# A change to a kernel

A Trainium2 kernel in raw Bass. Each change is traced through the code before it is run; then its result is given, and at the end why.

## The inputs

From the reference program:

~~~python
D_MODEL = 1024
BATCH = 1
SEQ = 256
DEPTH = 1
FOURIER_GROUPS = 4
FOURIER_GROUP_DIM = 128
D_FOURIER = FOURIER_GROUPS * FOURIER_GROUP_DIM
D_CONV = D_MODEL
CONV_WIDTH = 3
N_BRANCHES = 2
D_IN_PROJ = D_FOURIER + 3 * D_CONV + N_BRANCHES * D_MODEL
N_EXPERTS = 16
EC_CAPACITY = 2
D_EXPERT = 2048
N_MOD = 6
RMS_EPS = 1e-6
HEAD_DIM = 64
NSA_HEADS = 8
NSA_KV_GROUPS = 2
NSA_HPG = NSA_HEADS // NSA_KV_GROUPS
NSA_WIDTH = NSA_HEADS * HEAD_DIM
NSA_KV_WIDTH = NSA_KV_GROUPS * HEAD_DIM
CMP_LEN = 32
CMP_STRIDE = 16
CMP_HIDDEN = 2 * HEAD_DIM
SLC_BLOCK = 64
SLC_TOPN = 16
WINDOW = 512
MOBA_HEADS = 8
MOBA_WIDTH = MOBA_HEADS * HEAD_DIM
MOBA_BLOCK = 256
MOBA_TOPK = 3
TOTAL_HEADS = NSA_HEADS + MOBA_HEADS
Q_CHUNK = 32
COL_WIDTHS = (NSA_WIDTH, 6 * NSA_KV_WIDTH, 3 * NSA_HEADS, NSA_WIDTH, 3 * MOBA_WIDTH, MOBA_WIDTH, 2 * D_MODEL)
IN_COLS = NSA_WIDTH + 6 * NSA_KV_WIDTH + 3 * NSA_HEADS + NSA_WIDTH + 3 * MOBA_WIDTH + MOBA_WIDTH + 2 * D_MODEL
DEPTH_3 = 2
def setup_inputs(seed=0):
    out = dict(first_inputs(seed))
    for name, value in second_inputs(seed + 1).items():
        if name != "x":
            out[name + "_2"] = value
    for name, value in third_inputs(seed + 2).items():
        if name != "x":
            out[name + "_3"] = value
    return out
def setup_inputs(seed=0):
    import zlib
    import numpy as np
    out = dict(_drawn_inputs(seed))
    spreads = {}
    factors = {'g_norm_mix': 3.807,
     'b_gate': 8.0,
     'g_norm_moe': 5.534,
     'b_router': 8.0,
     'cmp_pe_k_2': 8.0,
     'na_rpb_3': 6.211,
     'diff_lambda_3': 6.296,
     'diff_subln_3': 2.78,
     'mla_q_norm_3': 8.0,
     'mla_kv_norm_3': 8.0}
    for name, (base, spread) in spreads.items():
        noise = np.random.default_rng([zlib.crc32(name.encode()), seed]).standard_normal(out[name].shape)
        drawn = base * np.exp(spread * noise) if base else spread * noise
        out[name] = __import__('jax').numpy.asarray(drawn.astype(out[name].dtype))
    for name, factor in factors.items():
        out[name] = (out[name] * factor).astype(out[name].dtype)
    return out
~~~

## The kernel

This version passes the check below. Parts that the changes do not touch are left out, as marked.

~~~python
import math
from contextlib import ExitStack
import numpy as np
import concourse.bass as bass
from concourse import mybir
ALU = mybir.AluOpType
ACT = mybir.ActivationFunctionType
AX_X = mybir.AxisListType.X
F32 = mybir.dt.float32
F32R = mybir.dt.float32r
P = 128
T = 256
TT = T // P
D = 1024
KT = D // P
EPS = 1e-6
NE = 16
CAP = 2 * T // NE
# ... lines 19 to 23 left out
NHEAD = 16
HD = 64
NCMP = (T - 32) // 16 + 1
# ... lines 27 to 33 stand in the diff
NA_SPAN = T // GRID_W
REL = 2 * T
NAREL = 2 * GRID_W
def t5_bucket(rel):
    nb, exact = 16, 8
    side = np.where(rel > 0, nb, 0)
    n = np.abs(rel)
    q = np.maximum(n, 1).astype(np.float32) / np.float32(exact)
    large = exact + (np.log(q) / np.float32(math.log(1024 / exact)) * np.float32(nb - exact)).astype(np.int32)
    return side + np.where(n < exact, n, np.minimum(large, nb - 1))
def build_constants():
    c = {}
    tok = np.arange(T)
    c["ident"] = np.eye(P)
    c["ones"] = np.ones((P, P))
    q, k = tok[:, None], tok[None, :]
    causal = np.where(q >= k, (q - k).astype(np.float64), BIG)
    c["dist"] = np.concatenate([causal[:P, :P], causal[P:, :]], axis=1)
    end = np.arange(16) * 16 + 31
    dc = np.where((q >= end[None, :]) & (np.arange(16)[None, :] < NCMP), (q - end[None, :]).astype(np.float64), BIG)
    c["cmpdist"] = dc.reshape(TT, P, 16).transpose(1, 0, 2).reshape(P, 32)
    c["cmpvalid"] = (tok >= 31).astype(np.float64).reshape(TT, P).T
    col = np.arange(GRID_W)
    start = np.clip(col - NA_COLS // 2, 0, GRID_W - NA_COLS)
    out = ~((col[None, :] >= start[:, None]) & (col[None, :] < start[:, None] + NA_COLS))
    c["nawin"] = np.tile(np.where(out, BIG, 0.0), (2, NA_SPAN))
    half = 16
    freq = np.float32(10000.0) ** (-np.arange(half, dtype=np.float32) / np.float32(half))
# ... lines 62 to 67 stand in the diff
    mult = sum(((np.abs(rel) <= w // 2) & (rel % d == 0)).astype(np.int64) for w, d in NDIL)
    add = np.zeros((P, REL))
    add[4:8] = np.where(mult > 0, -np.log(np.maximum(mult, 1)), BIG)
    names = list(c)
    kept = np.concatenate([c[n] for n in names], axis=1).astype(np.float32)
    at, pos = {}, 0
    for n in names:
        at[n] = (pos, c[n].shape[1])
        pos += c[n].shape[1]
    a = 2 * np.pi * (np.outer(tok, tok) % T) / T
    s = 1.0 / math.sqrt(T * P)
# ... lines 79 to 88 stand in the diff
    return [f"{prefix}{i}" for i in range(n)]
# ... lines 90 to 96 stand in the diff
          + ["wa0", "wa1", "wb0", "wb1", "wa2", "wa3", "wb2", "wb3"] + names("wo2_", 4))
AT = {n: i for i, n in enumerate(PIECES)}
LP = (names("n4_", 4) + ["qa0", "ka0", "va0", "qb0", "kb0", "vb0", "vc0", "cq", "ckv", "kr", "qc0", "kc0", "cqT", "ckvT"]
# ... lines 100 to 191 left out
def program(nc, a, cst_at, out):
    with ExitStack() as ctx:
        def sb(name, cols, parts=P):
            return ctx.enter_context(nc.sbuf_tensor(name, [parts, cols], F32))[:, :]
        def sem(name):
            return ctx.enter_context(nc.semaphore(name))
        def dram(name, shape):
            return nc.dram_tensor(name, shape, F32, kind="Internal").ap()
        def twice(name, cols):
            with nc.sbuf_tensor(name, [P, cols], F32) as t:
                t = t[:, :]
            return t, ctx.enter_context(nc.sbuf_tensor(name + "_r", [P, cols], F32R))[:, :]
# ... lines 204 to 211 left out
        arena, arena_r = twice("arena", ARENA)
        psum = ctx.enter_context(nc.psum_tensor("psum", [P, 8, 512], F32))[:, :, :]
        def K(name):
            o, n = cst_at[name]
            return cst[:, o:o + n]
        def R(at, kt, c=2):
            return arena_r[:, at:at + c * kt * T].rearrange("p (c k t) -> p c k t", c=c, k=kt)
        ident, ones = K("ident"), K("ones")
        class Place:
            def __init__(self, at):
                self.at = at
            def __call__(self, n):
                self.at += n
                assert self.at <= ARENA, self.at
# ... lines 226 to 233 stand in the diff
        v_at = pl.at
        vT = pl(KT * T).rearrange("p (k t) -> p k t", k=KT)
        cv = pl(KT * (T + 2)).rearrange("p (k t) -> p k t", k=KT)
        b_at = pl.at
        bT = pl(KT * T).rearrange("p (k t) -> p k t", k=KT)
        convH, convL = R(v_at, KT, 1)[:, 0], R(b_at, KT, 1)[:, 0]
        ga_at = pl.at
        gaT = pl(KT * T).rearrange("p (k t) -> p k t", k=KT)
        gbT = pl(KT * T).rearrange("p (k t) -> p k t", k=KT)
        Bcs = gbT.rearrange("p (g h) t -> p g (h t)", g=4)
        fmR = R(pl.at, 4)
        pl(2 * 4 * T)
        dfts = pl(TT * 2 * T).rearrange("p (k n) -> p k n", k=TT)
        dftg = pl(2 * P).rearrange("p (c n) -> p c n", c=2)
        vrow = pl(2 * P).rearrange("p (c n) -> p c n", c=2)
# ... lines 249 to 254 stand in the diff
        lamraw = early(LAYERS * P).rearrange("p (l n) -> p l n", l=LAYERS)
        lamprod = early(LAYERS * 2 * 32).rearrange("p (l c n) -> p l c n", l=LAYERS, c=2)
        assert early.at <= ga_at + KT * T
# ... lines 258 to 286 stand in the diff
        qaT = p2(4 * T).rearrange("p (k t) -> p k t", k=4)
        ksT = p2(2 * T).rearrange("p (g t) -> p g t", g=2)
        kwT = p2(2 * T).rearrange("p (g t) -> p g t", g=2)
        yR = R(3 * D, KT)
# ... lines 291 to 314 left out
        p3.at = 3 * D
# ... lines 316 to 336 left out
        p3.at = act_end
        t5b = p3(8 * TT * T).rearrange("p (h t n) -> p h t n", h=8, t=TT)
        pj.at = p3.at
        sbuf3 = pj(4 * T).rearrange("p (b n) -> p b n", b=4)
        silu = [sbuf3[:, 2 * b:2 * b + 2, :].rearrange("p b n -> p (b n)") for b in range(2)]
        def small(n, _p=[0]):
            _p[0] += n
            assert _p[0] <= 512
            return stat[:, _p[0] - n:_p[0]]
        neghalf = small(2)
# ... lines 347 to 352 stand in the diff
        lamneg = small(LAYERS)
        lamsum = small(4)
        lamexp = small(4)
        subg = small(LAYERS * HD).rearrange("p (l n) -> p l n", l=LAYERS)
        hstat = small(16)
        hrstd = small(8)
        halfs = small(8)
        subl = small(HD)
# ... lines 361 to 370 left out
        e_unit = sem("e_unit")
        w3_ready = [sem(f"w3_ready{i}") for i in range(RING)]
# ... lines 373 to 379 stand in the diff
        v_cols = sem("v_cols")
        c_act = sem("c_act")
        mod_mm = sem("mod_mm")
        mod_done = sem("mod_done")
        conv_done = sem("conv_done")
        z_done = sem("z_done")
# ... lines 386 to 391 stand in the diff
        g3_ready = sem("g3_ready")
        g3_free = [sem(f"g3_free{i}") for i in range(4)]
# ... lines 394 to 413 left out
        def chunk(blk, c):
            _, n, kt, width, c0, cols, at, _ = (CH1, CH2, CH3)[blk][c]
# ... lines 416 to 429 left out
        def piece(eng, i, l=None):
            if l is None:
                eng.wait_ge(g_ready, i + 1)
            else:
                eng.wait_ge(g3_ready, l * LPN + (i + 1))
        def bank_free(eng, i, l=None):
            if i >= 4:
                if l is None:
                    eng.wait_ge(g_free[i % 4], i // 4)
                else:
                    eng.wait_ge(g3_free[i % 4], l * (LPN // 4) + i // 4)
        def taken(eng, *idx, l=None):
            for i in sorted({i % 4: i for i in sorted(idx)}.values()):
                if l is None:
                    eng.wait_ge(g_free[i % 4], i // 4 + 1)
                else:
                    eng.wait_ge(g3_free[i % 4], l * (LPN // 4) + (i // 4 + 1))
        def G(i):
            return psum[:, i % 4, :]
# ... lines 449 to 495 left out
        def job3(j, l):
# ... lines 497 to 504 left out
            bias = nab[:, h, t, :] if kind == "na" else t5b[:, h + 4 * (kind == "dil"), t, :]
            return dict(q=qk[lo:lo + n, 4 * b + h // 2, qs], k=qk[lo:lo + n, 4 * b + 2 + h // 2, :], widths=[P] * TT,
                        bias=bias, v=[v3[:, b, i, h * HD:h * HD + HD] for i in range(TT)],
# ... lines 508 to 532 left out
        def _(sp):
            sp.dma_start(vrow[0:48, 0, :], a["b_ada"].rearrange("l (r n) -> (l r) n", n=P)).then_inc(in_vec, 16)
            for r0, n, t in ((48, 8, a["g_norm_mix"]), (56, 8, a["g_norm_moe"]), (64, 8, a["c"]),
                             (88, 8, None), (96, 16, a["b_gate"])):
                if t is not None:
                    sp.dma_start(vrow[r0:r0 + n, 0, :], t.rearrange("l (r n) -> (l r) n", n=P)).then_inc(in_vec, 16)
            sp.dma_start(vrow[72:96, 0, :], a["w_conv"].rearrange("l w (r n) -> (l w r) n", n=P)).then_inc(in_vec, 16)
            r0 = 0
            for t in ("norm_pre_2", "attn_norm_3", "ffn_norm_3", "mla_q_norm_3", "mla_kv_norm_3"):
                v = a[t].rearrange("l (r n) -> (l r) n", n=P)
                sp.dma_start(vrow[r0:r0 + v.shape[0], 1, :], v).then_inc(in_vec, 16)
                r0 += v.shape[0]
            for t in ("cmp_pe_k_2", "cmp_pe_v_2"):
                sp.dma_start(vrow[r0:r0 + 16, 1, :], a[t].rearrange("l (r c) d -> (l r) (c d)", c=2)).then_inc(in_vec, 16)
                r0 += 16
            sp.dma_start(t5tab[0:32, :], a["t5_table_3"]).then_inc(in_rel, 16)
            sp.dma_start(t5hot[0:32, :], a["c_rel"][0:32, 0:REL]).then_inc(in_rel, 16)
            sp.dma_start(diladd[0:8, :], a["c_rel"][0:8, REL:2 * REL]).then_inc(in_rel, 16)
            sp.dma_start(lamraw, a["diff_lambda_3"].rearrange("l c n -> l (c n)").partition_broadcast(P)).then_inc(in_lam, 16)
            sp.dma_start(subg, a["diff_subln_3"].partition_broadcast(P)).then_inc(in_lam, 16)
            sp.dma_start(cst, a["c_kept"]).then_inc(in_cst, 16)
            sp.dma_start(x, a["x"].rearrange("b (t p) d -> p (b t) d", p=P)).then_inc(in_x, 16)
            def unit(n, *moves):
                if n >= RING:
                    sp.wait_ge(g_ready, LAST[n - RING] + 1)
                for dst, src in moves:
                    sp.dma_start(dst, src).then_inc(w_ready[n % RING], 16)
            def cols(w, c0, n, kt=KT):
                return w.rearrange("l (k p) n -> p (l k) n", p=P)[:, 0:kt, c0:c0 + n]
            def dst(n, kt, c, at=0):
                return slot(n)[:, at:at + kt * c].rearrange("p (k c) -> p k c", k=kt)
            for i in range(12):
                n = UAT[f"ada{i}"]
                unit(n, (dst(n, KT, 512), cols(a["w_ada"], 512 * i, 512)))
                if i == 0:
                    sp.dma_start(gate_m, a["b_ada"][:, 2 * D:3 * D].partition_broadcast(P).squeeze(1)).then_inc(in_b1, 16)
# ... lines 569 to 575 stand in the diff
                unit(n, (dst(n, KT, 512), cols(a["w_in"], 512 * i, 512)))
            for i in range(2):
                n = UAT[f"wf{i}"]
# ... lines 579 to 586 left out
            def expert_unit(e, i):
# ... lines 588 to 594 left out
                sp.dma_start(d, src).then_inc(wm_ready[i % RINGM], 16)
            for i in [(N_MOE + j) % RING for j in range(RING)] + [RING]:
                prev = max(n for n in range(N_MOE) if n % RING == i) if i < RING else N_MOE - 1
                sp.wait_ge(g_ready, LAST[prev] + 1)
                expert_unit(0, i)
            with sp.Fori(0, NE - 1) as e:
                for i in range(RINGM, UPE):
                    sp.wait_ge(e_unit, e * UPE + (i - RINGM + 1))
                    expert_unit(e, i)
                for i in range(RINGM):
                    sp.wait_ge(e_unit, e * UPE + (i + RINGM + 1))
                    expert_unit(e + 1, i)
            for i in range(RINGM, UPE):
                sp.wait_ge(e_unit, (NE - 1) * UPE + (i - RINGM + 1))
                expert_unit(NE - 1, i)
            def unit2(name, *moves):
                n = U2AT[name]
                if n < RING:
                    sp.wait_ge(e_unit, (NE - 1) * UPE + RINGM + n + 1)
                else:
                    sp.wait_ge(g_ready, LAST2[n - RING] + 1)
                for d, src in moves:
                    sp.dma_start(d, src).then_inc(w2_ready[n % RING], 16)
# ... lines 618 to 639 left out
            for l in range(LAYERS):
                def unit3(name, *moves):
                    n = L3AT[name]
                    if n < RING and l == 0:
                        prev = max(m for m in LAST2 if m % RING == n)
                        sp.wait_ge(g_ready, LAST2[prev] + 1)
                    else:
                        m, ll = (n - RING, l) if n >= RING else (n + len(L3) - RING, l - 1)
                        if m in LAST3:
                            sp.wait_ge(g3_ready, ll * LPN + LAST3[m] + 1)
                        else:
                            sp.wait_ge(w3_dn, ll * 10 + 2 * (m - L3AT["dn0"]) + 2)
                    for d, src in moves:
                        sp.dma_start(d, src).then_inc(w3_ready[n % RING], 16)
# ... lines 654 to 663 left out
                if l == 0:
                    sp.wait_ge(x4_done, 1)
                    sp.wait_ge(rel_rep, 16)
                    for h in range(8):
                        for t in range(TT):
                            o = T - 1 - t * P
                            src = t5_rep[h, o:o + P * (REL - 1)].rearrange("(q w) -> q w", w=REL - 1)[:, 0:T]
                            sp.dma_start(t5b[:, h, t, :], src).then_inc(in_t5, 16)
# ... lines 672 to 679 left out
                for i in range(6):
                    kt = min(4, FT - 4 * i)
                    unit3(f"dn{i}", (dst3(L3AT[f"dn{i}"], kt, D), kcols(a["w_down_3"], 0, D, 4 * i, kt)))
            sp.wait_ge(y_out, 2)
            sp.dma_start(out.rearrange("b (t p) d -> p (b t) d", p=P), x).then_inc(s_out, 16)
            sp.wait_ge(s_out, 16)
        @block.gpsimd
        def _(pool):
            nc.gpsimd.memset(neghalf, -0.5).then_inc(consts_set, 1)
            nc.gpsimd.memset(csil.rearrange("p k n -> p (k n)"), 0.0).then_inc(consts_set, 1)
# ... lines 690 to 697 stand in the diff
                    pool.wait_ge(consts_set, 1)
                nc.gpsimd.tensor_tensor(rstd, rstd, neghalf, ALU.pow).then_inc(n_rstd, 1)
            rstd_of(0)
            pool.wait_ge(consts_set, 4)
# ... lines 702 to 710 left out
            pool.dma_start(na_rep.rearrange("r (q n) -> r q n", q=GRID_W),
                           na_row.unsqueeze(1).broadcast_to([56, GRID_W, NAREL])).then_inc(rel_na, 16)
            pool.wait_ge(rel_st, 16)
# ... lines 714 to 723 stand in the diff
            pool.dma_start(gbc, a["norm_post_2"].partition_broadcast(P).squeeze(1)).then_inc(in_post, 16)
            rstd_of(3)
# ... lines 726 to 737 left out
            def roots(dst_, src, widths, sq, ms, need, at):
# ... lines 739 to 742 left out
                pool.wait_ge(ms, at)
                n = widths[-1][1]
                return nc.gpsimd.tensor_tensor(dst_[:, 0:n], dst_[:, 0:n], halfs[:, 0:n], ALU.pow)
            for l in range(LAYERS):
                roots(rstd, ssq, [(0, 2, D)], n3_sq, n3_ms, l * 4 + 2, l * 2 + 1).then_inc(n3_rstd, 1)
# ... lines 748 to 752 left out
                roots(rstd, ssq, [(0, 2, D)], n3_sq, n3_ms, l * 4 + 4, l * 2 + 2).then_inc(n3_rstd, 1)
            pool.dma_start(gbc, a["final_norm_3"].unsqueeze(0).partition_broadcast(P).squeeze(1)).then_inc(in_fin, 16)
            roots(rstd, ssq, [(0, 2, D)], n3_sq, n3_ms, LAYERS * 4 + 2, LAYERS * 2 + 1).then_inc(n3_rstd, 1)
        @block.scalar
        def _(act):
            def squares(xn, src=x, sq=n_sq, done=None):
                for t in range(TT):
                    if done is not None:
                        act.wait_ge(done, t + 1)
                    nc.scalar.activation(xn[:, t, :], src[:, t, :], ACT.Square,
                                         accum_out=ssq[:, t:t + 1]).then_inc(sq, 1)
            act.wait_ge(v_cols, 1)
            act.wait_ge(consts_set, 2)
            nc.scalar.activation(csil[:, :, 0:1], vec1[:, 64:72].unsqueeze(2), ACT.Silu).then_inc(c_act, 1)
# ... lines 767 to 770 left out
            for u in range(12):
# ... lines 772 to 775 left out
                nc.scalar.copy(part[:, u % 2, :], G(i)).then_inc(g_free[i % 4], 1)
            high = High(act, 0)
            high.ahead(-1)
            for i in (AT["uf0"], AT["uf1"]):
# ... lines 780 to 782 left out
                nc.scalar.copy(uf[:, :, 256 * h:256 * h + 256],
                               G(i).rearrange("p (t n) -> p t n", t=TT)).then_inc(g_free[i % 4], 1)
            for g in range(4):
                i = AT[f"dfta{g}"]
                piece(act, i)
                nc.scalar.copy(Bcs[:, g, :], G(i)).then_inc(g_free[i % 4], 1)
            for nm, dstT in (("v", vT), ("b", bT)):
                for h in range(4):
# ... lines 791 to 793 left out
                    nc.scalar.copy(dstT[:, 2 * h:2 * h + 2, :],
                                   G(i).rearrange("p (k t) -> p k t", k=2)).then_inc(g_free[i % 4], 1)
            for h in range(4):
                high.ahead(C1AT[f"c{h}"])
            for b, (nm, dstT) in enumerate((("ga", gaT), ("gb", gbT))):
                for h in range(4):
                    i = AT[f"{nm}{h}"]
                    high.ahead(C1AT[f"{nm}{h}"])
                    piece(act, i)
                    for m in range(2):
                        k = 2 * h + m
                        o = nc.scalar.activation(dstT[:, k, :], G(i)[:, m * T:m * T + T], ACT.Sigmoid,
                                                 bias=vec1[:, 96 + 8 * b + k:97 + 8 * b + k])
                    o.then_inc(g_free[i % 4], 1)
# ... lines 808 to 826 stand in the diff
                nc.scalar.copy(hT.rearrange("p s n -> p (s n)"), psum[:, 3, :]).then_inc(e_hT, 1)
                act.wait_ge(e_unit, e * UPE + UPE)
                nc.scalar.copy(ysb, psum[:, 2, 0:T]).then_inc(e_y, 1)
# ... lines 830 to 832 left out
            squares(xn2, done=x2_done)
            high.ahead(-1)
            squares(xn3, done=x3_done)
            def take(name, d, func=ACT.Copy, scale=1.0, src=None, l=None):
# ... lines 837 to 840 left out
                return nc.scalar.activation(d, src, func, scale=scale).then_inc(free[i % 4], 1)
# ... lines 842 to 861 left out
            def exp_of(j, J, mins, exps, base=0, sbuf=sbuf):
# ... lines 863 to 865 left out
                nc.scalar.activation(sbuf[:, b, 0:nk], sbuf[:, b, 0:nk], ACT.Exp, bias=jmin[:, b:b + 1], scale=-1.0,
                                     accum_out=jsum[:, b:b + 1]).then_inc(exps, 1)
            def probs_of(j, J, turned, used, probs, base=0, pbuf=pbuf):
# ... lines 869 to 874 left out
                nc.scalar.copy(d, psum[0:w[0], 6, 0:len(w) * P]).then_inc(probs, 1)
# ... lines 876 to 910 left out
            Q = {"qa0": (0, -SC), "ka0": (2, 1.0), "qb0": (4, -((HD // 2) ** -0.5)), "kb0": (6, 1.0), "qc0": (8, -SC),
                 "kc0": (10, 1.0)}
            with act.Fori(0, LAYERS) as l:
# ... lines 914 to 917 left out
                for kind, n in PLAN3:
# ... lines 919 to 926 left out
                    if n in Q:
                        at, sc = Q[n]
# ... lines 929 to 935 left out
                    elif n == "kr":
                        take(n, krn, src=lambda g: two(g[:, 0:64]), l=l)
                        nc.scalar.drain()
                        for t in range(TT):
                            nc.scalar.activation(cqT[:, t, :], cqn[:, t, :], ACT.Square,
                                                 accum_out=hstat[:, t:t + 1]).then_inc(h_sq, 1)
                            nc.scalar.activation(ckvT[:, 0, t * P:t * P + P], ckvn[:, t, :], ACT.Square,
                                                 accum_out=hstat[:, 2 + t:3 + t]).then_inc(h_sq, 1)
# ... lines 944 to 976 left out
        def _(pe):
            def mm(o, l, r, s=True, e=True):
                return nc.tensor.matmul(o, l, r, start=s, stop=e)
# ... lines 980 to 983 left out
            def rows(i, w, kt, c0, width, xs, l=None):
                bank_free(pe, i, l)
                for t in range(TT):
                    for k in range(kt):
                        o = mm(G(i)[:, t * width:(t + 1) * width], xs[:, k, t * P:t * P + P], w[:, k, c0:c0 + width],
                               k == 0, k == kt - 1)
                return ready(o, l)
# ... lines 991 to 1041 left out
            mm(psum[0:8, 7, :], t5tab[0:32, :], t5hot[0:32, :]).then_inc(v_used, 1)
            pe.wait_ge(rel_src, 1)
            pe.wait_ge(c_act, 1)
            def mod_second(u):
# ... lines 1046 to 1050 left out
                else:
# ... lines 1052 to 1054 left out
                    mm(psum[:, 6 + r % 2, :], ones, part[:, u % 2, :]).then_inc(mod_mm, 1)
            for u in range(12):
# ... lines 1057 to 1063 left out
                o.then_inc(g_ready, 1)
# ... lines 1065 to 1070 left out
            pe.wait_ge(n_xn, 1)
# ... lines 1072 to 1076 left out
            for g in range(4):
# ... lines 1078 to 1081 left out
                o.then_inc(g_ready, 1)
            for h in range(2):
# ... lines 1084 to 1090 left out
                o.then_inc(g_ready, 1)
# ... lines 1092 to 1100 left out
            for h in range(4):
                rows3(AT[f"wo{h}"], 0, f"wo{h}", xs, counted=z_done if h == 0 else None)
# ... lines 1103 to 1118 stand in the diff
            for t in range(TT):
# ... lines 1120 to 1151 stand in the diff
                    w = slot(i, RINGM).rearrange("p (k c) -> p k c", k=2)
                    for k in range(2):
                        kk = 2 * (i % 4) + k
                        for j in range(4):
                            o = mm(psum[32 * j:32 * j + 32, i // 4, :], xeT[:, kk, :], w[:, k, 512 * j:512 * j + 512],
# ... lines 1157 to 1179 left out
            pe.wait_ge(n_xn, 3)
# ... lines 1181 to 1200 left out
            o.then_inc(g_ready, 1)
# ... lines 1202 to 1206 left out
            mm(G(i)[:, 0:2 * NCMP], w[:, 0:P], hk[:, 0, 0:2 * NCMP]).then_inc(g_ready, 1)
# ... lines 1208 to 1211 left out
            o.then_inc(g_ready, 1)
# ... lines 1213 to 1216 left out
            def turn(j, J, x_, p_, t_, base=0, sbuf=sbuf):
# ... lines 1218 to 1220 left out
                at = 0
# ... lines 1222 to 1361 left out
        def _(dve):
# ... lines 1363 to 1370 left out
            def modulated(first, A, B, l=None, whole=None):
                for h in range(4):
                    i = first + h
                    piece(dve, i, l)
                    d = temp(h) if whole is None else whole[:, 2 * h:2 * h + 2, :]
                    for m in range(2):
                        k = 2 * h + m
                        if B is None:
                            o = v.tensor_scalar(d[:, m, :], G(i)[:, m * T:m * T + T], A[:, k:k + 1], None, ALU.mult)
                        else:
                            o = v.tensor_scalar(d[:, m, :], G(i)[:, m * T:m * T + T], A[:, k:k + 1], B[:, k:k + 1],
                                                ALU.mult, ALU.add)
                    if whole is None:
                        v.drain()
                        o = parts(d, xs, slice(2 * h, 2 * h + 2))
                    o.then_inc((g_free if l is None else g3_free)[i % 4], 1)
# ... lines 1387 to 1434 left out
            for h in range(2):
                i = AT[f"dftb{h}"]
                piece(dve, i)
                parts(pair(G(i)), (fmR[:, 0], fmR[:, 1]), slice(2 * h, 2 * h + 2)).then_inc(g_free[i % 4], 1)
# ... lines 1439 to 1441 left out
            for h in range(4):
# ... lines 1443 to 1445 left out
                if h == 0:
                    taken(dve, *[AT[f"v{j}"] for j in range(4)])
                    taken(dve, *[AT[f"b{j}"] for j in range(4)])
                    dve.wait_ge(consts_set, 3)
                v.tensor_tensor(cv[:, 2 * h:2 * h + 2, 1:T + 1], pair(G(i)), vT[:, 2 * h:2 * h + 2, :],
                                ALU.mult).then_inc(g_free[i % 4], 1)
# ... lines 1452 to 1464 left out
                parts(temp(h), (convH, convL), slice(2 * h, 2 * h + 2)).then_inc(conv_done, 1)
# ... lines 1466 to 1468 left out
            for nm, gate in (("wf", gaT), ("wc", gbT)):
                for h in range(4):
# ... lines 1471 to 1476 left out
                    v.tensor_tensor(g, pair(G(i)), g, ALU.mult).then_inc(g_free[i % 4], 1)
                    if nm == "wc":
# ... lines 1479 to 1482 left out
                        parts(temp(h), xs, slice(2 * h, 2 * h + 2)).then_inc(z_done, 1)
                    low.ahead(C1AT[f"{nm}{h}"])
            for h in range(4):
                i = AT[f"wo{h}"]
                low.ahead(C1AT[f"wo{h}"])
                piece(dve, i)
                c = slice(256 * h, 256 * h + 256)
                mt = mtmp[:, 512 * (h % 2):512 * (h % 2) + 512].rearrange("p (t n) -> p t n", t=TT)
                v.tensor_tensor(mt, G(i).rearrange("p (t n) -> p t n", t=TT),
# ... lines 1492 to 1507 stand in the diff
            for t in range(TT):
                o = v.tensor_scalar(prob[:, t, :], ex[:, t, :], rrec[:, t:t + 1], None, ALU.mult)
            o.then_inc(r_prob, 1)
            i = AT["pt"]
            piece(dve, i)
            v.tensor_copy(work[0:NE, :], G(i)[0:NE, 0:T]).then_inc(g_free[i % 4], 1)
            for _ in range(CAP // 8):
                v.drain()
                v.max(top8[0:NE, :], work[0:NE, :])
# ... lines 1517 to 1554 stand in the diff
                dve.wait_ge(e_sc, e + 1)
                for t in range(TT):
                    a3 = acc[:, t, :].rearrange("p (j n) -> p j n", j=4)
                    o = v.tensor_tensor(a3, psum[:, 4:8, t * T:t * T + T], a3, ALU.add)
                o.then_inc(e_acc, 1)
                v.drain()
            for t in range(TT):
                v.tensor_tensor(acc[:, t, :], acc[:, t, :], gate_f, ALU.mult)
                v.drain()
                v.tensor_tensor(x[:, t, :], x[:, t, :], acc[:, t, :], ALU.add).then_inc(x2_done, 1)
# ... lines 1565 to 1576 left out
            def doubled(name, d):
# ... lines 1578 to 1582 left out
                o.then_inc(g_free[i % 4], 1)
# ... lines 1584 to 1589 left out
            o.then_inc(g_free[i % 4], 1)
# ... lines 1591 to 1626 left out
                    v.tensor_tensor_reduce(sbuf[:, b, 0:nk], scored, J["bias"], 1.0, 3e38,
                                           ALU.add, ALU.min, jmin[:, b:b + 1]).then_inc(m_, 1)
# ... lines 1629 to 1708 left out
            with dve.Fori(0, LAYERS) as l:
# ... lines 1710 to 1726 left out
                for kind, n in PLAN3:
# ... lines 1728 to 1759 left out
                    elif n == "uq1":
# ... lines 1761 to 1768 left out
                        v.tensor_tensor(x2, rp[:, 2, :, :, :], rp[:, 3, :, :, :], ALU.add).then_inc(rope_q, 1)
                    elif n == "ukv1":
# ... lines 1771 to 1777 left out
                        v.tensor_tensor(kcat[:, :, :, 80:96], wide[2], wide[3], ALU.add).then_inc(rope_k, 1)
# ... lines 1779 to 1781 left out
                for h in range(4):
                    i = LAT[f"mix{h}"]
                    piece(dve, i, l)
                    parts(pair(G(i)), (mixR[:, 0], mixR[:, 1]), slice(2 * h, 2 * h + 2)).then_inc(g3_free[i % 4], 1)
                for h in range(4):
# ... lines 1787 to 1789 left out
                    v.tensor_tensor(x[:, :, c], G(i).rearrange("p (t n) -> p t n", t=TT), x[:, :, c],
                                    ALU.add).then_inc(g3_free[i % 4], 1)
# ... lines 1792 to 1797 left out
                for i in range(11):
# ... lines 1799 to 1804 left out
                    parts(temp(i), (actR[:, 0], actR[:, 1]), slice(2 * i, 2 * i + 2)).then_inc(act_done, 1)
# ... lines 1806 to 1808 left out
                for q in range(4):
# ... lines 1810 to 1812 left out
                    v.tensor_tensor(xs, G(i), xs, ALU.add).then_inc(g3_free[i % 4], 1)
# ... lines 1814 to 1819 left out
INPUTS = ["x", "c", "w_ada", "b_ada", "g_norm_mix", "w_in", "b_gate", "w_fourier", "w_conv", "w_conv_out", "w_o",
          "g_norm_moe", "w_router", "b_router", "w_gate_e", "w_up_e", "w_down_e", "g_final", "norm_pre_2", "w_in_2",
          "cmp_pe_k_2", "cmp_w1_k_2", "cmp_w2_k_2", "cmp_pe_v_2", "cmp_w1_v_2", "cmp_w2_v_2", "w_branch_a_2",
          "w_branch_b_2", "w_o_2", "norm_post_2", "attn_norm_3", "w_in_3", "na_rpb_3", "diff_lambda_3",
          "diff_subln_3", "mla_q_norm_3", "w_uq_3", "mla_kv_norm_3", "w_ukv_3", "t5_table_3", "w_o_3", "ffn_norm_3",
          "w_gate_3", "w_up_3", "w_down_3", "final_norm_3"]
# ... lines 1826 to 1835 stand in the diff
    program(nc, handles, cst_at, out)
    r = run_bass_kernel_spmd(nc, [{"in_" + n: v for n, v in arrays.items()}], core_ids=[0])
    return r.results[0]["out"]
~~~

## The check

Each version is built for the chip and then run in the instruction-level simulator with its race detector on. The run must end, and the outputs must be finite and agree with the reference within bounds. A version can fail by a data race, a semaphore race, a deadlock, NaN or inf, wrong values, a read of memory that it has not written, or a refusal by the build. The simulator fills memory that was never written with NaN and refuses most reads of bytes that still belong to an earlier tile. The race detector takes semaphore waits and drains, with what follows from them, as order. Queue order serves between TensorE's matmuls and transposes, except in the row-tile case below; on another engine it does not order a compute instruction's write after an earlier compute instruction's read, whatever the distance. It also counts as data races, when nothing orders them, two engines on one PSUM bank and 32-partition quadrant, reads included; two matmuls from different row tiles of one tiling mode into one bank and quadrant; and two Pool instructions in which different Q7 cores both read or both write the same 16 partitions, the cores being counted from each operand's start partition. A wait on an engine's compute instruction covers its earlier compute instructions. Most reads of SBUF or PSUM bytes last written under another tensor's name are refused, padding included.

## Change 1, to the kernel above

~~~diff
--- before.py
+++ after.py
@@ -27,7 +27,7 @@
 DFF = ((8 * D + 3 * 256 - 1) // (3 * 256)) * 256
 FT = DFF // P
 LAYERS = 2
-ARENA = 19728
+ARENA = 21640
 GATE_UNITS = (4, 5, 10, 11)
 NDIL = ((128, 1), (512, 4), (2048, 16))
 GRID_W, NA_ROWS, NA_COLS = 64, 8, 16
@@ -62,6 +62,8 @@
     ang = (tok.astype(np.float32)[:, None] * freq[None, :]).astype(np.float32)
     for n, f in (("cos", np.cos), ("sin", np.sin)):
         c[n] = f(ang.astype(np.float64)).reshape(TT, P, half).transpose(1, 0, 2).reshape(P, TT * half)
+    c["slots"] = np.tile(np.arange(CAP) - 999.0, (P, 4))
+    c["fold"] = (np.arange(P)[:, None] % 32 == np.arange(NE)[None, :]).astype(np.float64)
     rel = np.arange(REL) - (T - 1)
     hot = np.zeros((P, REL))
     hot[t5_bucket(rel), np.arange(REL)] = 1.0
@@ -79,10 +81,7 @@
     dft_s = np.concatenate([np.cos(a) * s, np.sin(a) * s], axis=1).reshape(TT, P, 2 * T).transpose(1, 0, 2)
     b = 2 * np.pi * (np.outer(np.arange(P), np.arange(P)) % P) / P
     dft = np.concatenate([dft_s.reshape(P, TT * 2 * T), np.cos(b), -np.sin(b)], axis=1).astype(np.float32)
-    tri = (tok[:, None] < tok[None, :]).astype(np.float32).reshape(TT, P, T).transpose(1, 0, 2).reshape(P, TT * T)
-    slots = np.tile(np.arange(CAP), (P, NE)).astype(np.float32)
-    return kept, at, dft, np.concatenate([tri, slots], axis=1).astype(np.float32), \
-        np.concatenate([hot, add], axis=1).astype(np.float32)
+    return kept, at, dft, np.concatenate([hot, add], axis=1).astype(np.float32)
 def slope(i):
     return float(np.float32(2.0 ** (-8.0 * (i + 1) / NHEAD)))
 def names(prefix, n):
@@ -90,7 +89,7 @@
 PIECES = (names("ada", 12) + names("n1_", 4) + names("uf", 2) + names("dfta", 4) + names("dftb", 2)
           + names("v", 4) + names("b", 4) + names("c", 4) + names("ga", 4) + names("gb", 4)
           + names("wf", 4) + names("wc", 4) + names("wo", 4) + names("n2_", 4)
-          + ["rt"] + names("h2n", 4) + ["pt", "mk", "pos"]
+          + ["rt", "lg", "pt", "pm"]
           + names("n3_", 4) + names("qa", 2) + ["kc", "ks", "vs", "kw", "vw", "gnsa", "za0", "hk", "za1", "kcT", "vcn"]
           + names("qb", 2) + names("kb", 2) + names("vb", 2) + names("zb", 2)
           + names("mA", 4) + names("mB", 4) + names("yt", 4)
@@ -226,8 +225,6 @@
                 return arena[:, self.at - n:self.at]
         pl = Place(0)
         gate_m, gate_f, gbc = pl(D), pl(D), pl(D)
-        tri = pl(TT * T).rearrange("p (k t) -> p k t", k=TT)
-        slot_id = pl(NE * CAP).rearrange("p (e c) -> p e c", e=NE)
         base1 = pl.at
         uf = pl(TT * 512).rearrange("p (t n) -> p t n", t=TT)
         part = uf
@@ -249,6 +246,8 @@
         t5tab = pl(8)
         t5vec = pl(REL)
         narow = pl(NAREL)
+        wr = pl(KT * 32).rearrange("p (k e) -> p k e", k=KT)
+        brow = pl(NE)
         early = Place(ga_at)
         t5hot, diladd = early(REL), early(REL)
         csil = early(KT * 32).rearrange("p (k n) -> p k n", k=KT)
@@ -258,29 +257,29 @@
         xn1 = vT.rearrange("p k t -> p (k t)").rearrange("p (t d) -> p t d", t=TT)
         mtmp = uf.rearrange("p t n -> p (t n)")
         pm = Place(base1)
-        h2n = pm(TT * D).rearrange("p (t d) -> p t d", t=TT)
+        xn2 = pm(TT * D).rearrange("p (t d) -> p t d", t=TT)
         xTm = pm(KT * T).rearrange("p (k t) -> p k t", k=KT)
         acc = pm(TT * D).rearrange("p (t d) -> p t d", t=TT)
-        sel = pm(TT * NE * CAP).rearrange("p (t n) -> p t n", t=TT)
-        selw = pm(TT * NE * CAP).rearrange("p (t n) -> p t n", t=TT)
-        rep = pm(TT * P).rearrange("p (t j c) -> p t j c", t=TT, j=4)
+        sel = pm(TT * CAP).rearrange("p (t c) -> p t c", t=TT)
+        rep = pm(TT * P).rearrange("p (t n) -> p t n", t=TT)
         selT = pm(T)
+        xg = pm(T)
+        xs_e = pm(KT * CAP).rearrange("p (j c n) -> p j c n", j=4, c=2)
         xeT = pm(KT * CAP).rearrange("p (k c) -> p k c", k=KT)
         hT = pm(4 * P).rearrange("p (s n) -> p s n", s=4)
         sil = pm(512)
         gu = pm(512)
         ysb = pm(T)
-        wr = pm(KT * NE).rearrange("p (k e) -> p k e", k=KT)
-        brow = pm(NE)
+        lgp = pm(T)
         lg = pm(TT * NE).rearrange("p (t e) -> p t e", t=TT)
         ex = pm(TT * NE).rearrange("p (t e) -> p t e", t=TT)
         prob = pm(TT * NE).rearrange("p (t e) -> p t e", t=TT)
         work = pm(T)
         mk = pm(T)
+        cnt = pm(T)
         top8 = pm(8)
-        maskn = pm(TT * NE).rearrange("p (t e) -> p t e", t=TT)
-        posm = pm(TT * NE).rearrange("p (t e) -> p t e", t=TT)
-        xn2 = h2n
+        pp = pm((NE + 1) * 4).rearrange("p (e t c) -> p e t c", e=NE + 1, t=TT)
+        cur = pm(4)
         p2 = Place(D)
         zA = p2(D).rearrange("p (t n) -> p t n", t=TT)
         p2.at = 3 * D
@@ -347,6 +346,7 @@
         mod = small(48)
         Am, Bm, Af = small(8), small(8), small(8)
         ssq, rstd = small(2), small(2)
+        ssq4 = small(8)
         rsum, rrec = small(2), small(2)
         negmax = small(2)
         jmin, jsum, jrec = small(4), small(4), small(4)
@@ -373,7 +373,7 @@
         g_ready = sem("g_ready")
         g_free = [sem(f"g_free{i}") for i in range(4)]
         in_x, in_cst, in_vec, in_b1 = sem("in_x"), sem("in_cst"), sem("in_vec"), sem("in_b1")
-        in_moe, in_route = sem("in_moe"), sem("in_route")
+        in_moe = sem("in_moe")
         consts_set = sem("consts_set")
         n_sq, n_ms, n_rstd, n_xn = sem("n_sq"), sem("n_ms"), sem("n_rstd"), sem("n_xn")
         v_used = sem("v_used")
@@ -386,6 +386,8 @@
         x1_done = sem("x1_done")
         r_lg, r_exp, r_prob, r_sel = sem("r_lg"), sem("r_exp"), sem("r_prob"), sem("r_sel")
         e_rep, e_gath, e_xe, e_selTp, e_selT = (sem(n) for n in ("e_rep", "e_gath", "e_xe", "e_selTp", "e_selT"))
+        e_sel, e_xg, e_xeTp = sem("e_sel"), sem("e_xg"), sem("e_xeTp")
+        x1_sq, x1_red = sem("x1_sq"), sem("x1_red")
         e_sil, e_gu, e_hTp, e_hT = (sem(n) for n in ("e_sil", "e_gu", "e_hTp", "e_hT"))
         e_y, e_sc, e_acc = (sem(n) for n in ("e_y", "e_sc", "e_acc"))
         x2_done, x3_done = sem("x2_done"), sem("x3_done")
@@ -569,7 +571,9 @@
                     sp.dma_start(gate_f, a["b_ada"][:, 5 * D:6 * D].partition_broadcast(P).squeeze(1)).then_inc(in_b1, 16)
                     sp.dma_start(dfts, a["c_dft"][:, 0:TT * 2 * T].rearrange("p (k n) -> p k n", k=TT)).then_inc(in_b1, 16)
                     sp.dma_start(dftg, a["c_dft"][:, TT * 2 * T:].rearrange("p (k n) -> p k n", k=2)).then_inc(in_b1, 16)
-                    sp.dma_start(arena[:, 3 * D:3 * D + 1024], a["c_moe"]).then_inc(in_moe, 16)
+                    sp.wait_ge(consts_set, 6)
+                    sp.dma_start(wr[:, :, 0:NE], a["w_router"].rearrange("l (k p) e -> p (l k) e", p=P)).then_inc(in_moe, 16)
+                    sp.dma_start(brow, a["b_router"].partition_broadcast(P).squeeze(1)).then_inc(in_moe, 16)
                     sp.dma_start(gbc, a["g_final"].unsqueeze(0).partition_broadcast(P).squeeze(1)).then_inc(in_moe, 16)
             for i in range(11):
                 n = UAT[f"win{i}"]
@@ -690,8 +694,12 @@
             nc.gpsimd.memset(cv.rearrange("p k t -> p (k t)"), 0.0).then_inc(consts_set, 1)
             nc.gpsimd.memset(narow, 0.0).then_inc(consts_set, 1)
             nc.gpsimd.memset(halfs, -0.5).then_inc(consts_set, 1)
+            nc.gpsimd.memset(wr.rearrange("p k e -> p (k e)"), 0.0).then_inc(consts_set, 1)
             def rstd_of(k):
-                pool.wait_ge(n_sq, 2 * k + 2)
+                if k == 1:
+                    pool.wait_ge(x1_red, 1)
+                else:
+                    pool.wait_ge(n_sq, 2 * k + 2 if k == 0 else 2 * k)
                 nc.gpsimd.tensor_scalar(rstd, ssq, 1.0 / D, EPS, ALU.mult, ALU.add).then_inc(n_ms, 1)
                 pool.wait_ge(n_ms, k + 1)
                 if k == 0:
@@ -714,10 +722,8 @@
             pool.dma_start(t5_rep[:, 0:P * REL].rearrange("r (q n) -> r q n", q=P),
                            t5_row.unsqueeze(1).broadcast_to([8, P, REL])).then_inc(rel_rep, 16)
             pool.wait_ge(rel_na, 16 * 10)
-            pool.wait_ge(x1_done, 4)
-            pool.dma_start(wr, a["w_router"].rearrange("l (k p) e -> p (l k) e", p=P)).then_inc(in_route, 16)
-            pool.dma_start(brow, a["b_router"].partition_broadcast(P).squeeze(1)).then_inc(in_route, 16)
             rstd_of(1)
+            pool.wait_ge(n_xn, 2)
             nc.gpsimd.memset(acc.rearrange("p t d -> p (t d)"), 0.0).then_inc(e_acc, 1)
             rstd_of(2)
             pool.wait_ge(x3_done, TT)
@@ -808,19 +814,29 @@
             for nm in ("wf", "wc", "wo"):
                 for h in range(4):
                     high.ahead(C1AT[f"{nm}{h}"])
-            act.wait_ge(x1_done, 4)
             act.wait_ge(n_rstd, 1)
             act.wait_ge(n_xn, 1)
-            squares(xn2)
+            for h in range(4):
+                act.wait_ge(x1_done, h + 1)
+                c = slice(256 * h, 256 * h + 256)
+                for t in range(TT):
+                    o = nc.scalar.activation(xn1[:, t, c], x[:, t, c], ACT.Square, accum_out=ssq4[:, 4 * t + h:4 * t + h + 1])
+                o.then_inc(x1_sq, 1)
+            for h in (1, 3):
+                i = AT[f"n2_{h}"]
+                piece(act, i)
+                for m in range(2):
+                    k = 2 * h + m
+                    o = nc.scalar.activation(xTm[:, k, :], G(i)[:, m * T:m * T + T], ACT.Identity,
+                                             bias=mod[:, 24 + k:25 + k], scale=Af[:, k:k + 1])
+                o.then_inc(g_free[i % 4], 1)
             act.wait_ge(r_lg, 1)
             for t in range(TT):
                 nc.scalar.activation(ex[:, t, :], lg[:, t, :], ACT.Exp, bias=negmax[:, t:t + 1],
                                      accum_out=rsum[:, t:t + 1]).then_inc(r_exp, 1)
-            for h in range(4):
-                i = AT[f"h2n{h}"]
-                piece(act, i)
-                nc.scalar.copy(h2n[:, h // 2, 512 * (h % 2):512 * (h % 2) + 512], G(i)).then_inc(g_free[i % 4], 1)
             with act.Fori(0, NE) as e:
+                act.wait_ge(e_gath, e + 1)
+                nc.scalar.copy(xg, psum[:, 3, 0:T]).then_inc(e_xg, 1)
                 act.wait_ge(e_unit, e * UPE + 4)
                 nc.scalar.activation(sil, psum[:, 0, :], ACT.Silu).then_inc(e_sil, 1)
                 act.wait_ge(e_hTp, e + 1)
@@ -1103,16 +1119,20 @@
             pe.wait_ge(n_xn, 2)
             turn_x(AT["n2_0"], xn2)
             taken(pe, *range(AT["n2_0"], AT["n2_0"] + 4))
-            pe.wait_ge(in_moe, 16 * 2)
-            pe.wait_ge(in_route, 16 * 2)
-            rows(AT["rt"], wr, KT, 0, NE, xTm)
-            for h in range(4):
-                i = AT[f"h2n{h}"]
-                bank_free(pe, i)
-                for m in range(4):
-                    k = 4 * (h % 2) + m
-                    o = nc.tensor.transpose(G(i)[:, m * P:m * P + P], xTm[:, k, (h // 2) * P:(h // 2) * P + P], ident)
-                o.then_inc(g_ready, 1)
+            pe.wait_ge(in_moe, 16 * 3)
+            i = AT["rt"]
+            bank_free(pe, i)
+            for m in range(2):
+                for j in range(4):
+                    k = 4 * m + j
+                    o = mm(G(i)[32 * j:32 * j + 32, 0:T], wr[:, k, :], xTm[:, k, :], m == 0, m == 1)
+            o.then_inc(g_ready, 1)
+            i = AT["lg"]
+            bank_free(pe, i)
+            taken(pe, AT["rt"])
+            for t in range(TT):
+                o = mm(G(i)[:, t * NE:t * NE + NE], lgp[:, t * P:t * P + P], K("fold"))
+            o.then_inc(g_ready, 1)
             pe.wait_ge(r_prob, 1)
             i = AT["pt"]
             bank_free(pe, i)
@@ -1120,32 +1140,28 @@
                 o = nc.tensor.transpose(G(i)[0:NE, t * P:t * P + P], prob[:, t, :], ident)
             o.then_inc(g_ready, 1)
             pe.wait_ge(r_sel, 1)
-            i = AT["mk"]
+            i = AT["pm"]
             bank_free(pe, i)
             for t in range(TT):
-                o = nc.tensor.transpose(G(i)[:, t * NE:t * NE + NE], mk[0:NE, t * P:t * P + P], ident[0:NE, 0:NE])
+                o = nc.tensor.transpose(G(i)[:, t * NE:t * NE + NE], cnt[0:NE, t * P:t * P + P], ident[0:NE, 0:NE])
             o.then_inc(g_ready, 1)
-            taken(pe, AT["mk"])
-            i = AT["pos"]
-            bank_free(pe, i)
-            for t in range(TT):
-                for k in range(TT):
-                    o = mm(G(i)[:, t * NE:t * NE + NE], tri[:, k, t * P:t * P + P], maskn[:, k, :], k == 0, k == 1)
-            o.then_inc(g_ready, 1)
-            pe.wait_ge(r_sel, 2)
-            taken(pe, *range(AT["h2n0"], AT["pos"] + 1))
+            taken(pe, *range(AT["rt"], AT["pm"] + 1))
             def landed_e(e, i):
                 pe.wait_ge(wm_ready[i % RINGM], e * (16 * UPE // RINGM) + 16 * (i // RINGM + 1))
             with pe.Fori(0, NE) as e:
-                for k in range(KT):
-                    for t in range(TT):
-                        o = mm(psum[:, 3, k * CAP:k * CAP + CAP], h2n[:, t, k * P:k * P + P],
-                               sel[:, t, bass.ds(e * CAP, CAP)], t == 0, t == 1)
+                pe.wait_ge(e_sel, e + 1)
+                for t in range(TT):
+                    for j in range(4):
+                        o = mm(psum[32 * j:32 * j + 32, 3, 0:T], sel[:, t, :], xn2[:, t, T * j:T * j + T], t == 0, t == 1)
                 o.then_inc(e_gath, 1)
                 pe.wait_ge(e_rep, e + 1)
                 for t in range(TT):
-                    o = nc.tensor.transpose(psum[:, 2, t * P:t * P + P], rep[:, t, :, :].rearrange("p j c -> p (j c)"), ident)
+                    o = nc.tensor.transpose(psum[:, 2, t * P:t * P + P], rep[:, t, :], ident)
                 o.then_inc(e_selTp, 1)
+                pe.wait_ge(e_xg, e + 1)
+                for c in range(2):
+                    o = nc.tensor.transpose(psum[:, 3, T + c * P:T + c * P + P], xg[:, c * P:c * P + P], ident)
+                o.then_inc(e_xeTp, 1)
                 pe.wait_ge(e_xe, e + 1)
                 for i in range(8):
                     landed_e(e, i)
@@ -1492,16 +1508,28 @@
                                 gate_m[:, c].unsqueeze(1).broadcast_to([P, TT, 256]), ALU.mult).then_inc(g_free[i % 4], 1)
                 v.drain()
                 v.tensor_tensor(x[:, :, c], x[:, :, c], mt, ALU.add).then_inc(x1_done, 1)
+            dve.wait_ge(x1_sq, 4)
+            v.tensor_reduce(ssq, ssq4.rearrange("p (t h) -> p t h", t=TT), AX_X, ALU.add).then_inc(x1_red, 1)
             normed(1, xn2)
-            modulated(AT["n2_0"], Af, mod[:, 24:32], whole=xTm)
+            for h in (0, 2):
+                i = AT[f"n2_{h}"]
+                piece(dve, i)
+                for m in range(2):
+                    k = 2 * h + m
+                    o = v.tensor_scalar(xTm[:, k, :], G(i)[:, m * T:m * T + T], Af[:, k:k + 1], mod[:, 24 + k:25 + k],
+                                        ALU.mult, ALU.add)
+                o.then_inc(g_free[i % 4], 1)
             i = AT["rt"]
             piece(dve, i)
-            dve.wait_ge(in_moe, 16 * 2)
-            dve.wait_ge(in_route, 16 * 2)
+            v.tensor_copy(lgp, G(i)[:, 0:T]).then_inc(g_free[i % 4], 1)
+            i = AT["lg"]
+            piece(dve, i)
+            dve.wait_ge(in_moe, 16 * 3)
             v.tensor_tensor(lg, G(i)[:, 0:TT * NE].rearrange("p (t e) -> p t e", t=TT),
                             brow.unsqueeze(1).broadcast_to([P, TT, NE]), ALU.add).then_inc(g_free[i % 4], 1)
             v.drain()
             v.tensor_reduce(negmax, lg, AX_X, ALU.max, negate=True).then_inc(r_lg, 1)
+            v.memset(pp.rearrange("p e t c -> p (e t c)"), 0.0)
             dve.wait_ge(r_exp, TT)
             v.reciprocal(rrec, rsum)
             v.drain()
@@ -1517,38 +1545,38 @@
                 v.drain()
                 v.match_replace(work[0:NE, :], top8[0:NE, :], work[0:NE, :], -1.0)
             v.drain()
-            v.tensor_scalar(mk[0:NE, :], work[0:NE, :], 0.0, None, ALU.is_lt).then_inc(r_sel, 1)
-            i = AT["mk"]
+            v.tensor_scalar(mk[0:NE, :], work[0:NE, :], 0.0, None, ALU.is_lt)
+            v.drain()
+            v.tensor_tensor_scan(cnt[0:NE, :], mk[0:NE, :], mk[0:NE, :], 0.0, ALU.add, ALU.bypass)
+            v.drain()
+            v.scalar_tensor_tensor(cnt[0:NE, :], mk[0:NE, :], -1000.0, cnt[0:NE, :], ALU.mult, ALU.add).then_inc(r_sel, 1)
+            for t in range(TT):
+                v.tensor_copy(pp[:, 0:NE, t, 1], prob[:, t, :])
+            i = AT["pm"]
             piece(dve, i)
-            v.tensor_copy(maskn, G(i)[:, 0:TT * NE].rearrange("p (t e) -> p t e", t=TT)).then_inc(g_free[i % 4], 1)
-            v.drain()
-            i = AT["pos"]
-            piece(dve, i)
-            v.scalar_tensor_tensor(posm, maskn, -1000.0, G(i)[:, 0:TT * NE].rearrange("p (t e) -> p t e", t=TT),
-                                   ALU.mult, ALU.add).then_inc(g_free[i % 4], 1)
-            v.drain()
-            v.tensor_scalar(posm, posm, 1000.0, None, ALU.add)
-            v.drain()
-            for t in range(TT):
-                s3 = sel[:, t, :].rearrange("p (e c) -> p e c", e=NE)
-                o = v.tensor_tensor(s3, slot_id, posm[:, t, :].unsqueeze(2).broadcast_to([P, NE, CAP]), ALU.is_equal)
-            o.then_inc(r_sel, 1)
-            v.drain()
-            for t in range(TT):
-                s3 = sel[:, t, :].rearrange("p (e c) -> p e c", e=NE)
-                w3 = selw[:, t, :].rearrange("p (e c) -> p e c", e=NE)
-                v.tensor_tensor(w3, s3, prob[:, t, :].unsqueeze(2).broadcast_to([P, NE, CAP]), ALU.mult)
-            v.drain()
+            v.tensor_copy(pp[:, 0:NE, :, 0], G(i)[:, 0:TT * NE].rearrange("p (t e) -> p e t", t=TT)).then_inc(g_free[i % 4], 1)
+            def chosen(e):
+                v.drain()
+                v.tensor_copy(cur, pp.rearrange("p e t c -> p (e t c)")[:, bass.ds(e * 4, 4)])
+                v.drain()
+                for t in range(TT):
+                    o = v.tensor_scalar(sel[:, t, :], K("slots")[:, 0:CAP], cur[:, 2 * t:2 * t + 1], None, ALU.is_equal)
+                o.then_inc(e_sel, 1)
+            chosen(0)
             dve.wait_ge(e_acc, 1)
+            per_k = [t.rearrange("p (j c) -> p j c", j=4).unsqueeze(3).broadcast_to([P, 4, 2, CAP]) for t in (Af, mod[:, 24:32])]
             with dve.Fori(0, NE) as e:
                 for t in range(TT):
-                    o = v.tensor_copy(rep[:, t, :, :],
-                                      selw[:, t, bass.ds(e * CAP, CAP)].unsqueeze(1).broadcast_to([P, 4, CAP]))
+                    o = v.tensor_scalar(rep[:, t, :], K("slots"), cur[:, 2 * t:2 * t + 1], cur[:, 2 * t + 1:2 * t + 2],
+                                        ALU.is_equal, ALU.mult)
                 o.then_inc(e_rep, 1)
-                dve.wait_ge(e_gath, e + 1)
-                v.tensor_copy(xeT.rearrange("p k c -> p (k c)"), psum[:, 3, 0:KT * CAP]).then_inc(e_xe, 1)
+                dve.wait_ge(e_xeTp, e + 1)
+                v.tensor_tensor(xs_e, psum[:, 3, T:2 * T].rearrange("p (c j n) -> p j c n", c=2, j=4), per_k[0], ALU.mult)
+                v.drain()
+                v.tensor_tensor(xeT.rearrange("p (j c) n -> p j c n", j=4), xs_e, per_k[1], ALU.add).then_inc(e_xe, 1)
                 dve.wait_ge(e_selTp, e + 1)
                 v.tensor_copy(selT, psum[:, 2, 0:T]).then_inc(e_selT, 1)
+                chosen(e + 1)
                 dve.wait_ge(e_sil, e + 1)
                 dve.wait_ge(e_unit, e * UPE + 8)
                 v.tensor_tensor(gu, sil, psum[:, 1, :], ALU.mult).then_inc(e_gu, 1)
@@ -1826,10 +1854,10 @@
 def kernel(**inputs):
     import concourse.bacc as bacc
     from concourse.bass_utils import run_bass_kernel_spmd
-    nc = bacc.Bacc("TRN2", target_bir_lowering=False, num_devices=1)
-    kept, cst_at, dft, moe, rel = build_constants()
+    nc = bacc.Bacc("TRN2", target_bir_lowering=False, num_devices=1, dynamic_dma_scratch_size=8192)
+    kept, cst_at, dft, rel = build_constants()
     arrays = {n: np.ascontiguousarray(inputs[n]) for n in INPUTS}
-    arrays.update(c_kept=kept, c_dft=dft, c_moe=moe, c_rel=rel)
+    arrays.update(c_kept=kept, c_dft=dft, c_rel=rel)
     handles = {n: nc.dram_tensor("in_" + n, v.shape, mybir.dt.from_np(v.dtype), kind="ExternalInput").ap()
                for n, v in arrays.items()}
     out = nc.dram_tensor("out", (1, T, D), F32, kind="ExternalOutput").ap()
~~~

### Trace

1. Hunks in diff order.
- `ARENA` becomes 21640; the constants gain `slots` [128,128] and `fold` [128,16]; `c_moe` (`tri`, slot ids) goes.
- `PIECES`: the eight entries from `rt` to `pos` become `rt, lg, pt, pm`.
- Layout: `base1` falls 1024 columns; `wr`, `brow` move behind `narow`; `xn2`, `sel`, `rep`, `xg`, `xs_e`, `lgp`, `cnt`, `pp`, `cur` are new, resized or redefined; `ssq4` is added.
- Semaphores: `in_route` goes; `e_sel`, `e_xg`, `e_xeTp`, `x1_sq`, `x1_red` come.
- SP loads `wr`, `brow` after `consts_set` 6. Pool clears `wr` and changes the `rstd_of` counts.
- ACT squares x by 256-column chunk, takes half of the n2 modulation, and copies `xg`.
- PE: router in column tiles, fold, `cnt` transpose, gather into bank 3.
- DVE: scan, `pp`, `chosen`, modulation after the gather. DMA scratch is 8192.

2. Space. The arena grows 1912 columns, 7648 B; cst grows 144 columns, 576 B; together 8224 B. Scratch falls from 16384 to 8192. The net is +32 B; the total is not printed, so the earlier slack cannot be formed. No printed line shows a refusal.

3. Layout by hand. `base1`=3072, `uf` to 4096, `vT` 4096–6144, `cv` to 8208, `bT` to 10256, `gaT` to 12304, `gbT` to 14352, fmR to 16400, `dfts` 17424, `dftg` 17680, `vrow` 17936, `t5tab` 17944, `t5vec` 18456, `narow` 18584, `wr` 18840, `brow` 18856. In pm: `xn2` 3072–5120, `xTm` to 7168, `acc` to 9216, `sel` 9280, `rep` 9536, `selT` 9792, `xg` 10048, `xs_e` 10304, `xeT` 10560, `hT` 11072, `sil`/`gu` 12096, `ysb` 12352, `lgp` 12608, ending at `cur` 13552. `wr` is not overlaid by pm.

4. Does the ACT square into `xn1` (4096–6144) race? `convH` lies there, read by PE for wc. ACT waits `x1_done` h+1, which follows PE's wo0 and so wc. Could PE's wo operand `xs` lie there? The first modulation fills `xs` while `xn1` is still being turned, and `xs` coexists with `convH`, so it stands elsewhere. x is read only in finished columns c. DVE later writes `xn2` over half of `xn1` after `dve.wait_ge(x1_sq, 4)`, which also orders its own last `mtmp` read through `x1_done` 4. Closed.

5. Do the norm counts fit? `ssq4` column 4t+h reduces to `ssq[t]`. `rstd_of(1)` waits `x1_red` 1; `n_sq` now reaches 2, 4, 6, 8 from the other square passes, and k=2 waits 4, k=3 waits 6, k=4 waits 8. These match.

6. Can `wr` be unwritten or raced? Pool memsets: neghalf 1, csil 2, cv 3, narow 4, halfs 5, wr 6. SP waits 6, then fills 16 of 32 columns; the other 16 hold zero. `in_moe` reaches 48 over three DMAs; PE and DVE wait 48. SP's wait depends on memsets that need nothing, so no cycle arises.

7. Indices: n2 is 56–59, rt 60, lg 61, pt 62, pm 63; banks 0–3, and n3 keeps bank 0. `g_free[1]` is raised by DVE for wo1, ACT for n2_1, DVE for lg; PE's bank wait and g_ready order each before the next. ACT and DVE modulate from different banks. PE's `taken` over n2 covers both writers before rt.

8. Router: `G(i)[32*j:32*j+32, 0:T]`, m=0 starts, m=1 adds. Four j quadrants share bank 0. The Trainium skill (PSUM) gives the clear as bank × quadrant, so j=1 does not clear j=0; all are full-row matmuls. Rows 32j+e hold k=j and 4+j; `fold` sums p%32==e. `lgp` is copied whole before `taken(pe, AT["rt"])` passes. Logits are right.

9. Positions: the scan gives 1..32 inclusively at chosen tokens; with -1000 they become -999..-968. `slots` run from 0-999 to 31-999, equal. Unchosen tokens hold 0..32, no match. Float32 holds all exactly. Drains stand between the steps. `pp` is cleared, then gets prob (c=1) and position (c=0); `chosen(0)` drains first.

10. Loop, e=0. `chosen(0)` raises `e_sel` to 1. PE gathers into bank 3, columns 0:256: partition 32j+slot, feature 256j+n; each quadrant starts at t=0. The bank is free by `taken(pe, *range(AT["rt"], AT["pm"] + 1))`. ACT waits `e_gath` 1, copies `xg`, and `e_xg` 1 holds PE off bank 3 until then. The transposes put feature 256j+128c+n at column 256+128c+32j+slot; DVE reads `(c j n)` as j c n, k=2j+c, matching `Af` as `(j c)`. Three free dims appear already in the RoPE `tensor_tensor` operands such as `wide[2]`. DVE's drain separates `xs_e` from its use.

11. Does `chosen(e + 1)` overwrite `sel` or `cur` in use? DVE has waited `e_xeTp` e+1, behind PE's gather e. The opening drain covers the `rep` read of `cur`; the next covers the new `cur` before `sel`. At e=7, `cur` takes columns 32–36. At e=15, `bass.ds(64,4)` ends at 68, the size of `pp`, and those are zeros. `e_sel` ends at 17, a surplus.

12. `rep` e+1 is written after `e_selTp` e+1. `xg` e+1 waits `e_gath` e+2, after PE's transposes. Bank 3 is reused by hTp, then read by ACT under `e_hT`; PE's matching wait is in omitted lines, whose order the diff leaves alone. Bank 2 is read by DVE before `e_gu`, so later PE use follows. PE waits `e_rep`, `e_xg`, `e_xe`; DVE waits `e_xeTp`; ACT waits `e_gath`: no ring closes, since `e_rep` needs nothing from this trip.

13. `acc` clear: Pool now waits `n_xn` 2, after `x1_done` 4, hence after PE's conv reads and DVE's `cv` reads. After the loop ACT squares into `xn2` behind `x2_done`, following all gathers. ACT's odd n2 chunks read `Af` and `mod` written by DVE long before `n_xn` 2.

14. Weighing. No fault is certain or visible. The riskiest access is the overwrite of `sel` by `chosen(e + 1)`; `dve.wait_ge(e_xeTp, e + 1)` closes it. What remains is the unprinted space total and the halved scratch. The forecast is a pass.

Verdict before the run: it passes the check (chance of passing: 80 in 100).

### Result

The version passed the check. It also gave the right result on a Trainium2 chip.

## Why change 1 passed

A near version failed with a data race:

~~~text
PsumBankConflict: PSUM bank conflict (core 0): Activation READ(psum) and the earlier DVE READ(psum) both use PSUM bank 0, partitions 0-31, and nothing orders them: the earlier instruction is DVE instruction #182 and engine Activation is only synchronized with DVE instructions through #181.
[cut]
~~~

From that version to this one:

~~~diff
--- before.py
+++ after.py
@@ -388,5 +388,5 @@
         e_rep, e_gath, e_xe, e_selTp, e_selT = (sem(n) for n in ("e_rep", "e_gath", "e_xe", "e_selTp", "e_selT"))
         e_sel, e_xg, e_xeTp = sem("e_sel"), sem("e_xg"), sem("e_xeTp")
-        x1_sq, x1_red, x_act = sem("x1_sq"), sem("x1_red"), sem("x_act")
+        x1_sq, x1_red = sem("x1_sq"), sem("x1_red")
         e_sil, e_gu, e_hTp, e_hT = (sem(n) for n in ("e_sil", "e_gu", "e_hTp", "e_hT"))
         e_y, e_sc, e_acc = (sem(n) for n in ("e_y", "e_sc", "e_acc"))
@@ -823,10 +823,12 @@
                     o = nc.scalar.activation(xn1[:, t, c], x[:, t, c], ACT.Square, accum_out=ssq4[:, 4 * t + h:4 * t + h + 1])
                 o.then_inc(x1_sq, 1)
-            for h in range(4):
+            for h in (1, 3):
                 i = AT[f"n2_{h}"]
                 piece(act, i)
-                k = 2 * h + 1
-                nc.scalar.activation(xTm[:, k, :], G(i)[:, T:2 * T], ACT.Identity, bias=mod[:, 24 + k:25 + k],
-                                     scale=Af[:, k:k + 1]).then_inc(x_act, 1)
+                for m in range(2):
+                    k = 2 * h + m
+                    o = nc.scalar.activation(xTm[:, k, :], G(i)[:, m * T:m * T + T], ACT.Identity,
+                                             bias=mod[:, 24 + k:25 + k], scale=Af[:, k:k + 1])
+                o.then_inc(g_free[i % 4], 1)
             act.wait_ge(r_lg, 1)
             for t in range(TT):
@@ -1510,11 +1512,12 @@
             v.tensor_reduce(ssq, ssq4.rearrange("p (t h) -> p t h", t=TT), AX_X, ALU.add).then_inc(x1_red, 1)
             normed(1, xn2)
-            for h in range(4):
+            for h in (0, 2):
                 i = AT[f"n2_{h}"]
                 piece(dve, i)
-                k = 2 * h
-                v.tensor_scalar(xTm[:, k, :], G(i)[:, 0:T], Af[:, k:k + 1], mod[:, 24 + k:25 + k], ALU.mult, ALU.add)
-                dve.wait_ge(x_act, h + 1)
-                v.drain().then_inc(g_free[i % 4], 1)
+                for m in range(2):
+                    k = 2 * h + m
+                    o = v.tensor_scalar(xTm[:, k, :], G(i)[:, m * T:m * T + T], Af[:, k:k + 1], mod[:, 24 + k:25 + k],
+                                        ALU.mult, ALU.add)
+                o.then_inc(g_free[i % 4], 1)
             i = AT["rt"]
             piece(dve, i)
~~~

The easiest place to break was the Af modulation, now shared by ACT and DVE. `for h in (1, 3)` on ACT gives pieces 57 and 59, banks 1 and 3. `for h in (0, 2)` on DVE gives 56 and 58, banks 0 and 2. Each engine raises `g_free[i % 4]` for its own piece, and `taken(pe, *range(AT["n2_0"], AT["n2_0"] + 4))` makes PE collect both engines' halves of `xTm` before the router.

The near version cut each bank in two: DVE read `G(i)[:, 0:T]`, ACT read `G(i)[:, T:2 * T]`. Both waited only for the same piece. `dve.wait_ge(x_act, h + 1)` came after DVE's read, so it protected PE's reuse of the bank and did not order the two reads. The message names an Activation read and DVE read #182 on bank 0, partitions 0-31; the pair is likely the two halves of `n2_0`.

The deciding rule is in the check and the message: two engines on one bank and quadrant need an order, reads included, disjoint columns or not. The Trainium skill (PSUM) says the same of silicon: ScalarE and VectorE reads collide and mostly return wrong data. The near version on a chip: not run.

The trace in hindsight. The forecast was right. Step 7 decided it: "ACT and DVE modulate from different banks", with indices 56–59 and banks 0–3 that recount correctly. It gave this one sentence, and step 14 ranked the overwrite of `sel` as riskiest instead; that access is closed by the quoted `e_xeTp` wait.

The sums recount: 7648 + 576 = 8224 B, less 8192 leaves 32 B; `cur` ends at 13552; `e_sel` ends at 17.

Step 4's place for `xs` was inferred from left-out lines, and step 12's reuse of bank 3 after `e_hT` rested on them too. The pass settles the open space total and the halved DMA scratch for this build, and the chip run gave the right result.

To carry over. When PSUM evacuation is split between ScalarE and VectorE, compute the bank of each engine's piece and check that no two unordered reads share a bank and quadrant. Disjoint columns do not help, nor does a wait placed after the read.
